# A change to a kernel

A Trainium2 kernel in raw Bass. Each change is traced through the code before it is run; then its result is given, and at the end why.

## The inputs

From the reference program:

~~~python
D_MODEL = 1024
BATCH = 1
SEQ = 1024
DEPTH = 1
N_MEM = 256
ML_HEADS = 4
ML_DIM = 1024
ML_HEAD_DIM = ML_DIM // ML_HEADS
ML_CHUNK = 128
HG_EXPAND = 128
HG_DIM = 1024
HG_HEADS = HG_DIM // HG_EXPAND
HG_VDIM = HG_DIM // HG_HEADS
HG_CHUNK = 64
X_HEADS = 4
X_HEAD_DIM = D_MODEL // X_HEADS
D_FF = 2816
CONV_W = 3
EPS = 1e-6
IN_SPLITS = (2 * ML_DIM, ML_DIM, ML_DIM, 4 * ML_HEADS,
             HG_DIM, HG_DIM, HG_DIM, HG_DIM, HG_DIM,
             D_MODEL, D_MODEL)
IN_DIM = 4 * ML_DIM + 4 * ML_HEADS + 5 * HG_DIM + 2 * D_MODEL
kernel_name = "hybrid_mlstm_hgrn2_gated_merge_encoder"
_drawn_inputs = setup_inputs
def setup_inputs(seed: int = 0) -> dict:
    key = jax.random.key(seed)
    ks = jax.random.split(key, 26)
    f32 = jnp.float32
    def nrm(k, shape, scale):
        return jax.random.normal(k, shape, f32) * scale
    def gain(k, shape):
        return 1.0 + 0.02 * jax.random.normal(k, shape, f32)
    fbias_mask = jnp.array([0.0, 1.0, 0.0, 1.0], f32)[:, None]
    ml_gate_b = (fbias_mask * jnp.linspace(3.0, 6.0, ML_HEADS, dtype=f32)[None, :])[None] \
        + nrm(ks[6], (DEPTH, 4, ML_HEADS), 0.1)
    return {
        "x": nrm(ks[0], (BATCH, SEQ, D_MODEL), 1.0),
        "mem": nrm(ks[1], (BATCH, N_MEM, D_MODEL), 1.0),
        "norm_mix_g": gain(ks[2], (DEPTH, D_MODEL)),
        "w_in": nrm(ks[3], (DEPTH, D_MODEL, IN_DIM), D_MODEL ** -0.5),
        "ml_conv_w": nrm(ks[4], (DEPTH, CONV_W, 2 * ML_DIM), CONV_W ** -0.5),
        "ml_conv_b": nrm(ks[5], (DEPTH, 2 * ML_DIM), 0.02),
        "ml_gate_b": ml_gate_b,
        "ml_norm_g": gain(ks[7], (DEPTH, ML_DIM)),
        "hg_lb": nrm(ks[8], (2, DEPTH + 1, HG_DIM), 0.1),
        "hg_norm_g": gain(ks[9], (DEPTH, HG_DIM)),
        "w_branch_m": nrm(ks[10], (DEPTH, ML_DIM, D_MODEL), ML_DIM ** -0.5),
        "w_branch_h": nrm(ks[11], (DEPTH, HG_DIM, D_MODEL), HG_DIM ** -0.5),
        "w_out": nrm(ks[12], (DEPTH, D_MODEL, D_MODEL), D_MODEL ** -0.5),
        "norm_x_g": gain(ks[13], (DEPTH, D_MODEL)),
        "norm_mem_g": gain(ks[14], (DEPTH, D_MODEL)),
        "w_q_x": nrm(ks[15], (DEPTH, D_MODEL, D_MODEL), D_MODEL ** -0.5),
        "w_kv_x": nrm(ks[16], (DEPTH, D_MODEL, 2 * D_MODEL), D_MODEL ** -0.5),
        "w_o_x": nrm(ks[17], (DEPTH, D_MODEL, D_MODEL), D_MODEL ** -0.5),
        "norm_ffn_g": gain(ks[18], (DEPTH, D_MODEL)),
        "w_up": nrm(ks[19], (DEPTH, D_MODEL, 2 * D_FF), D_MODEL ** -0.5),
        "ffn_conv_w": nrm(ks[20], (DEPTH, CONV_W, D_FF), CONV_W ** -0.5),
        "ffn_conv_b": nrm(ks[21], (DEPTH, D_FF), 0.02),
        "w_down": nrm(ks[22], (DEPTH, D_FF, D_MODEL), D_FF ** -0.5),
        "norm_final_g": gain(ks[23], (D_MODEL,)),
    }
def setup_inputs(seed=0):
    import zlib
    import numpy as np
    out = dict(_drawn_inputs(seed))
    spreads = {}
    factors = {'norm_mix_g': 3.933,
     'ml_conv_b': 64.0,
     'ml_norm_g': 21.671,
     'hg_lb': 8.0,
     'hg_norm_g': 8.0,
     'norm_x_g': 8.0,
     'norm_mem_g': 8.0,
     'norm_ffn_g': 14.424,
     'ffn_conv_b': 19.316,
     'norm_final_g': 8.441}
    for name, (base, spread) in spreads.items():
        noise = np.random.default_rng([zlib.crc32(name.encode()), seed]).standard_normal(out[name].shape)
        drawn = base * np.exp(spread * noise) if base else spread * noise
        out[name] = __import__('jax').numpy.asarray(drawn.astype(out[name].dtype))
    for name, factor in factors.items():
        out[name] = (out[name] * factor).astype(out[name].dtype)
    return out
~~~

## The kernel

This version passes the check below. Parts that the changes do not touch are left out, as marked.

~~~python
from contextlib import ExitStack
import concourse.bass as bass
from concourse import mybir
ALU = mybir.AluOpType
ACT = mybir.ActivationFunctionType
F32 = mybir.dt.float32
F32R = mybir.dt.float32r
U8 = mybir.dt.uint8
AX_X = mybir.AxisListType.X
P = 128
D = 1024
T = 1024
M = 256
KT = D // P
NT = T // P
HALF = T // 2
BC = 256
# ... lines 18 to 21 left out
LEVELS = 7
ROWS = 36
# ... lines 24 to 26 left out
class Blk:
    def __init__(self, base, i=0, step=0):
        self.base, self.i, self.step = base, i, step
        self.slot = base % 2
    def ahead(self, k):
        return Blk(self.base + k, self.i, self.step)
    def count(self, k=0):
        return self.i * self.step + (self.base + 1 + k) if self.step else self.base + 1 + k
    def slot_dmas(self):
        c = 16 * (self.base // 2 + 1)
        return self.i * (8 * self.step) + c if self.step else c
    def unit(self, u, k=0):
        c = FIRST_UNITS + 4 * (self.base - k - KV - 1) + u + 1
        return self.i * (4 * self.step) + c if self.step else c
KV = 8
# ... lines 42 to 68 left out
class Line:
    def __init__(self, eng, sem):
        self.eng, self.sem, self.n = eng, sem, 0
    def __call__(self, ins):
        self.n += 1
        ins.then_inc(self.sem, 1)
        self.eng.wait_ge(self.sem, self.n)
    def free(self, ins):
        self.n += 1
        ins.then_inc(self.sem, 1)
    def restart(self):
        self.eng.sem_clear(self.sem)
        self.n = 0
def signal(eng, ins, sem, value):
    ins.then_inc(sem, 1)
    eng.wait_ge(sem, value)
# ... lines 85 to 95 left out
def build(nc, A, out):
    x, mem = A["x"][0], A["mem"][0]
    w_in = A["w_in"][0].rearrange("(k p) n -> p k n", p=P)
    def wk(name):
        return A[name][0].rearrange("(k p) n -> p k n", p=P)
    with ExitStack() as ctx:
        def sb(name, shape, dt=F32, c=ctx):
            return c.enter_context(nc.sbuf_tensor(name, shape, dt))
        def sem(name):
            return ctx.enter_context(nc.semaphore(name))
# ... lines 106 to 115 left out
        mergedT = dram("merged_T", [D, T])
        x2_d = dram("x_after_mix", [T, D])
        x3_d = dram("x_after_attention", [T, D])
        attT_d = dram("attended_T", [D, T])
        kxT_d = dram("mem_keys_T", [D, M])
        vx_d = dram("mem_values", [M, D])
        ident = sb("ident", [P, P])
        lmask = sb("lmask", [P, LEVELS, P], U8)
        cmask = sb("cmask", [P, 2, P])
        ones = sb("ones", [P, P])
        sel8 = sb("sel8", [ROWS, 8])
# ... lines 127 to 130 left out
        colT = sb("colT", [P, 200])
        lb_raw = colT[:, 0:32].rearrange("p (d l h) -> p d l h", d=2, l=2)
        hg_g, ml_g, mcb = colT[:, 32:40], colT[:, 40:48], colT[:, 48:64]
        mcw = colT[:, 64:112].rearrange("p (w k) -> p w k", w=3)
        fcb = colT[:, 112:134]
        fcw = colT[:, 134:200].rearrange("p (w k) -> p w k", w=3)
# ... lines 137 to 146 left out
        per_hg = sb("per_hg", [P, 1])
        eps_col = sb("eps_col", [P, 1])
        gcol = sb("gcol", [P, 2])
        raw = sb("raw", [P, 2, KT * BC])
        whi = sb("whi", [P, 2, KT, BC], F32R)
        wlo = sb("wlo", [P, 2, KT, BC], F32R)
        ev = sb("ev", [P, 4, HALF])
        w4 = raw[:, :, :].rearrange("p s (k n) -> p s k n", k=KT)
        a_hi = sb("a_hi", [P, KT, T], F32R)
        with ExitStack() as c:
# ... lines 157 to 164 stand in the diff
            gf = sb("gf", [ROWS, T], F32, c)
            gm = sb("gm", [ROWS, T], F32, c)
            gbc = sb("gbc", [ROWS, T], F32, c)
            gw = sb("gw", [ROWS, 3, T], F32, c)
            greset = sb("greset", [ROWS, T], F32, c)
            gms = sb("gms", [ROWS, NT], F32, c)
            gre = sb("gre", [ROWS, NT], F32, c)
            prow = sb("prow", [P, 2, P], F32, c)
            gdec = sb("gdec", [ROWS, NT], F32, c)
            gds = sb("gds", [ROWS, NT, 8], F32, c)
            lmask_f = sb("lmask_f", [P, LEVELS, P], F32, c)
# ... lines 176 to 210 left out
        with ExitStack() as c:
            acc = sb("acc", [P, NT, D], F32, c)
            with ExitStack() as c1:
                kx = sb("kx", [P, 8, M], F32, c1)
                vx = sb("vx", [P, 2, D], F32, c1)
# ... lines 216 to 220 left out
                with ExitStack() as c2:
                    na = dict(xn=sb("xn_A", [P, XN, D], F32, c2), junk=sb("junk_A", [P, D], F32, c2), gb=sb("gb_A", [P, D], F32, c2))
            with ExitStack() as c1:
                ga = sb("ga", [P, 2, T], F32, c1)
                h_hi = sb("h_hi", [P, 2, T], F32R, c1)
                h_lo = sb("h_lo", [P, 2, T], F32R, c1)
                gfin = sb("gfin", [P, D], F32, c1)
        ps = ctx.enter_context(nc.psum_tensor("ps", [P, 8, 512], F32))
        psw = ps[:, :, :].rearrange("p b n -> p (b n)")
        const_ld, param_ld, g2_ld, ones_done, col_tr, col_ready, col_done, w_ld0 = [
# ... lines 231 to 238 stand in the diff
            sem(n) for n in ("dve_line", "pool_line", "h_qld", "h_vld", "h_sig", "h_init", "h_lv", "h_upd")]
        h_updy, h_yc, h_pred, h_diag, h_kdt, h_kd, h_u, h_s = [
            sem(n) for n in ("h_updy", "h_yc", "h_pred", "h_diag", "h_kdt", "h_kd", "h_u", "h_s")]
        h_o, h_ss, h_sq, h_rs, h_gate, h_silu, h_y, h_yt = [
            sem(n) for n in ("h_o", "h_ss", "h_sq", "h_rs", "h_gate", "h_silu", "h_y", "h_yt")]
        h_ytc, h_st, conv_rd, conv_sig, conv_st, m_kt, m_kn, m_sel = [
            sem(n) for n in ("h_ytc", "h_st", "conv_rd", "conv_sig", "conv_st", "m_kt", "m_kn", "m_sel")]
        m_sc, m_arg, m_exp, m_p, m_kw, m_qw, m_in, m_hm = [
            sem(n) for n in ("m_sc", "m_arg", "m_exp", "m_p", "m_kw", "m_qw", "m_in", "m_hm")]
        m_uf, m_ub, m_c, m_ss, m_rs, m_q_ld, m_k_ld, m_one = [
            sem(n) for n in ("m_uf", "m_ub", "m_c", "m_ss", "m_rs", "m_q_ld", "m_k_ld", "m_one")]
        m_e_ld = [sem("m_e_ld%d" % k) for k in range(2)]
        m_w_ld = [sem("m_w_ld%d" % k) for k in range(2)]
        m_og, m_y, m_yt, m_ytc, m_st, op_hi, op_lo, gt_ld0 = [
            sem(n) for n in ("m_og", "m_y", "m_yt", "m_ytc", "m_st", "op_hi", "op_lo", "gt_ld0")]
        gt_ld1, gt_sig, br_done, br_st0, br_st1, kx_ld, a_sc, a_mx = [
            sem(n) for n in ("gt_ld1", "gt_sig", "br_done", "br_st0", "br_st1", "kx_ld", "a_sc", "a_mx")]
        a_exp, a_nrm, a_tr, a_pt, a_att, a_ev, a_st, acc_ld = [
            sem(n) for n in ("a_exp", "a_nrm", "a_tr", "a_pt", "a_att", "a_ev", "a_st", "acc_ld")]
        f_conv, f_gelu, f_mul, f_hi, f_lo, f_dn, f_acc, fin_sq = [
            sem(n) for n in ("f_conv", "f_gelu", "f_mul", "f_hi", "f_lo", "f_dn", "f_acc", "fin_sq")]
        fin_rs, fin_mul, fin_st, h_sgate, h_q, h_keys, h_ksum = [
            sem(n) for n in ("fin_rs", "fin_mul", "fin_st", "h_sgate", "h_q", "h_keys", "h_ksum")]
        m_v_ld, m_o_ld = [
            sem(n) for n in ("m_v_ld", "m_o_ld")]
        a_ld = [sem("a_ld%d" % k) for k in range(KT)]
# ... lines 265 to 279 stand in the diff
                sp.dma_start(w4[:, b.slot], src).then_inc(w_ld[b.slot], 16)
            def stream(base, count, col):
                with sp.Fori(0, count // 2) as i:
                    for j in range(2):
# ... lines 284 to 301 stand in the diff
            with sp.Fori(0, 8) as i:
                for j, col in ((0, 0), (1, 2048)):
                    c = sp.snap(i * BC + col)
                    weights(Blk(B_ML + j, i, 2), w_in[:, :, at(c, BC)])
            stream(B_GATE, 8, MERGE_COL)
            wbh, wbm = wk("w_branch_h"), wk("w_branch_m")
            for j in range(4):
                weights(Blk(B_BRANCH + 2 * j), wbh[:, :, j * BC:(j + 1) * BC])
                weights(Blk(B_BRANCH + 2 * j + 1), wbm[:, :, j * BC:(j + 1) * BC])
            for b0, name in ((B_OUT, "w_out"), (B_Q, "w_q_x"), (B_O, "w_o_x")):
                for j in range(4):
                    weights(Blk(b0 + j), wk(name)[:, :, j * BC:(j + 1) * BC])
            wup = wk("w_up")
            raw_dn = raw[:, :, :].rearrange("p s (k n) -> p s k n", k=2)
            def up_weights(g, half):
                c = g.times(BC, half * FF)
                weights(g.up(half), wup[:, :, at(c if isinstance(c, int) else sp.snap(c), BC)])
            def down_weights(g, before):
                b, r = g.down(before), g.times(BC, -before * BC)
                sp.wait_ge(w_lo, b.count(-2))
                rows_ = A["w_down"][0][at(r if isinstance(r, int) else sp.snap(r), BC), :]
                sp.dma_start(raw_dn[:, b.slot], rows_.rearrange("(k p) n -> p k n", p=P)).then_inc(w_ld[b.slot], 16)
# ... lines 324 to 330 left out
            with sp.Fori(0, FF_TURNS) as i:
# ... lines 332 to 336 left out
        def _(pool):
            line = Line(pool, pool_line)
            line(pool.memset(ones[:], 1.0))
            line(pool.memset(per_ml[:], 1.0 / BC))
            line(pool.memset(per_hg[:], 1.0 / P))
            line(pool.memset(eps_col[:], EPS))
            signal(pool, pool.memset(negh[:], -0.5), ones_done, 1)
            def norm_rs(w):
                pool.wait_ge(n_sq, w + 1)
                if w >= NT:
                    pool.wait_ge(n_mul, w - NT + 1)
# ... lines 348 to 357 stand in the diff
                        A["ml_conv_w"][0].rearrange("w (k p) -> (w k) p", p=P), A["ffn_conv_b"].rearrange("a (k p) -> (a k) p", p=P),
                        A["ffn_conv_w"][0].rearrange("w (k p) -> (w k) p", p=P)):
                n = src.shape[0]
                pool.dma_start(prow[r % 112:r % 112 + n, r // 112], src).then_inc(param_ld, 16)
                r += n
            gbias = A["ml_gate_b"][0].rearrange("g h -> h g")
# ... lines 364 to 369 stand in the diff
            for d in range(2):
                pool.dma_start(gi[BWD * d:BWD * d + 4], gT[8 * d:8 * d + 4, :]).then_inc(grow_ld, 16)
                pool.dma_start(gf[BWD * d:BWD * d + 4], gT[8 * d + 4:8 * d + 8, :]).then_inc(grow_ld, 16)
            pool.wait_ge(grow_dve, 2)
            pool.dma_start(rowsD[0], gbc[:]).then_inc(rows_st, 16)
            pool.wait_ge(grow_act, 2)
            pool.dma_start(rowsD[1], gw[:, 0]).then_inc(rows_st, 16)
            pool.wait_ge(st[0], 16 * 13)
            pool.wait_ge(st[1], 16 * 12)
            pool.wait_ge(rows_st, 32)
            pool.wait_ge(grow_act, 4)
            pool.wait_ge(g_tr, 1)
            def load_q(h):
                for k in range(3):
                    r = h * P + k * D if isinstance(h, int) else pool.snap(h * P + k * D)
                    pool.dma_start(qfb[:, k], hT[at(r, P), :]).then_inc(h_qld, 16)
            def load_v(h):
                for k in range(2):
                    c = h * P + k * D if isinstance(h, int) else pool.snap(h * P + k * D)
                    pool.dma_start(vg[:, k], hN[:, at(c, P)].rearrange("(c p) n -> p c n", p=P)).then_inc(h_vld, 16)
            def hg_pool(h, last):
# ... lines 391 to 394 left out
                for c in range(2):
                    pool.wait_ge(conv_sig, h * 2 + c + 1)
                    line(pool.tensor_tensor(cv[:], cv[:], cs[:], ALU.mult))
# ... lines 398 to 400 left out
                signal(pool, pool.tensor_tensor(gv, gv, vg[:, 1], ALU.mult), h_silu, h + 1)
                pool.wait_ge(h_ss, h + 1)
                line(pool.tensor_tensor(rstd[:, 1], ss[:, 1], per_hg[:].to_broadcast([P, 8]), ALU.mult))
                line(pool.tensor_tensor(rstd[:, 1], rstd[:, 1], eps_col[:].to_broadcast([P, 8]), ALU.add))
                signal(pool, pool.tensor_tensor(rstd[:, 1], rstd[:, 1], negh[:].to_broadcast([P, 8]), ALU.pow), h_rs, h + 1)
# ... lines 406 to 409 left out
            pool.wait_ge(st[0], 16 * 21)
            pool.wait_ge(st[1], 16 * 20)
# ... lines 412 to 416 left out
            def ml_cols(j, k):
                return at(j * BC + k * D if isinstance(j, int) else pool.snap(j * BC + k * D), BC)
# ... lines 419 to 424 left out
            def load_rows(dst, kind, j, h, loaded):
                for d in range(2):
                    r = BWD * d + j if isinstance(j, int) else pool.snap(j + BWD * d)
                    o = HALF * (d ^ h)
                    pool.dma_start(dst[:, d, o:o + HALF], rowsD[kind, at(r, 1), o:o + HALF].to_broadcast([P, HALF])).then_inc(loaded, 16)
# ... lines 430 to 439 left out
            pool.wait_ge(st[0], 16 * 29)
            pool.wait_ge(st[1], 16 * 28)
            load_mv(0)
            def ml_pool(j, first, last=False):
# ... lines 444 to 446 left out
                for s in range(NT):
                    jump = NT - 1 - 2 * s
                    if s:
# ... lines 450 to 455 left out
                        pool.tensor_tensor(view(qw, s % 2 * 4 * P, [2 * P, 2], [P, 2], [1, P]),
                                           view(mq, s * P, [jump * P, 2], [T, 2], [1, P]),
                                           view(wrow, s * P, [T + jump * P, 2], [0, 2], [1, P]), ALU.mult).then_inc(m_qw, 1)
                    if s < NT - 1:
                        if s >= 2:
                            pool.wait_ge(m_ub, j * (NT - 1) + s - 1)
                        pool.tensor_tensor(kw[:, s % 2], view(kN, s * BC, [jump * BC, 2], [1, BC]),
                                           view(hcol, 2 * NT + 2 * s, [2 * jump + 1, 2], [0, BC]), ALU.mult).then_inc(m_kw, 1)
# ... lines 464 to 490 left out
            def operand_loads(dst, src, tiles, loaded):
                for k in tiles:
                    pool.dma_start(dst[:, k], src[k * P:(k + 1) * P, :]).then_inc(loaded[k], 16)
            def gate_loads(q):
                j, kind, c = q // 4, 1 - q // 2 % 2, q % 2
                r = kind * D + j * BC + c * P
# ... lines 497 to 499 left out
            operand_loads(a_raw, yT_d[D:2 * D, :], range(KT), a_ld)
            pool.wait_ge(m_st, 64)
            operand_loads(b_raw, yT_d[0:D, :], range(KT), b_ld)
            pool.wait_ge(st[0], 16 * 37)
            pool.wait_ge(st[1], 16 * 36)
# ... lines 505 to 513 left out
            for j in range(4):
                pool.dma_start(acc[:, :, j * BC:(j + 1) * BC], x[:, j * BC:(j + 1) * BC].rearrange("(t p) n -> p t n", p=P)) \
                    .then_inc(x_ld[j], 16)
            pool.wait_ge(br_done, 16)
            pool.dma_start(na["gb"][:], A["norm_x_g"].to_broadcast([P, D])).then_inc(g2_ld, 16)
            pool.dma_start(kx[:], kxT_d.rearrange("(k p) m -> p k m", p=P)).then_inc(kx_ld, 16)
            pool.dma_start(vx[:], vx_d.rearrange("(c p) n -> p c n", p=P)).then_inc(kx_ld, 16)
            for t in range(NT):
                norm_rs(10 + t)
# ... lines 523 to 527 left out
            pool.dma_start(na["gb"][:], A["norm_ffn_g"].to_broadcast([P, D])).then_inc(g2_ld, 16)
            for t in range(NT):
                norm_rs(18 + t)
            pool.wait_ge(n_lo, 26)
            pool.dma_start(gfin[:], A["norm_final_g"].rearrange("(a n) -> a n", a=1).to_broadcast([P, D])).then_inc(acc_ld, 16)
            for t in range(NT):
                pool.wait_ge(fin_sq, t + 1)
                line(pool.tensor_scalar(rstd[:, 1, t:t + 1], ss[:, 1, t:t + 1], 1.0 / D, EPS, ALU.mult, ALU.add))
                signal(pool, pool.tensor_tensor(rstd[:, 1, t:t + 1], rstd[:, 1, t:t + 1], negh[:], ALU.pow), fin_rs, t + 1)
        @block.scalar
        def _(act):
            line = Line(act, act_line)
            def split_hi(b, sem=None, value=None):
                act.wait_ge(w_ld[b.slot], b.slot_dmas())
                if sem is not None:
                    act.wait_ge(sem, value)
                elif b.step or b.base >= KV + 3:
                    act.wait_ge(unit_done, b.ahead(-2).unit(3))
                elif b.base >= 2:
                    act.wait_ge(unit_done, FIRST_UNITS if b.base == KV + 2 else b.base - 1)
                signal(act, act.activation(whi[:, b.slot], w4[:, b.slot], ACT.Copy), w_hi, b.count())
            def unit_out(b, u):
                act.wait_ge(unit_done, b.unit(u))
# ... lines 551 to 558 stand in the diff
                    src = acc[:, t]
                if w >= NT:
                    act.wait_ge(n_rs, w - NT + 1)
                signal(act, act.activation(bufs["junk"][:], src, ACT.Square,
                                           accum_out=ss[:, 0, w % NT:w % NT + 1]), n_sq, w + 1)
            def norm_hi(w, t, hi):
                act.wait_ge(n_tr, w + 1)
                b0 = (4 + 2 * (w % 2)) * 512
                signal(act, act.activation(hi[:, :, t * P:(t + 1) * P],
                                           psw[:, b0:b0 + D].rearrange("p (k t) -> p k t", k=KT), ACT.Copy), n_hi, w + 1)
            def kv_out(n):
                act.wait_ge(unit_done, n + 1)
                if n >= 2:
                    act.wait_ge(kv_st[n % 2], 16 * (n // 2))
                signal(act, act.activation(ev[:, n % 2], ps[:, n % 2], ACT.Copy), ev_done, n + 1)
                dst = kxT_d[n * BC:(n + 1) * BC, :] if n < 4 else vx_d[:, (n - 4) * BC:(n - 3) * BC]
# ... lines 575 to 595 stand in the diff
                signal(act, act.activation(ev[0:16, u], ps[0:16, u], ACT.Copy), ev_done, KV + 1 + u)
            act.dma_start(gT.rearrange("g (u n) -> g u n", u=2), ev[0:16, 0:2]).then_inc(st[0], 16)
            def raw_block(b, dst, stores):
                split_hi(b.ahead(1))
                for c in range(2):
                    if stores[c] is not None:
                        act.wait_ge(st[c], stores[c])
                    for u in (2 * c, 2 * c + 1):
                        unit_out(b, u)
                    dst(c)
            def put_t(t, row):
                def go(c):
                    r = row + c * P if isinstance(row, int) else row[c]
                    act.dma_start(t[at(r, P), :].rearrange("p (u n) -> p u n", u=2), ev[:, 2 * c:2 * c + 2]).then_inc(st[c], 16)
                return go
            def put_n(t, col):
                def go(c):
                    act.dma_start(t[c * 512:(c + 1) * 512, at(col, BC)].rearrange("(j p) n -> p j n", p=P),
                                  ev[:, 2 * c:2 * c + 2].rearrange("p u (j n) -> p (u j) n", n=BC)).then_inc(st[c], 16)
# ... lines 615 to 630 left out
            for b in range(2):
                ins = act.activation(qc[:, 12 * b:12 * b + 12],
                                     view(ps, (4 + b) * 512, [ROWS, 12], [BWD, 2], [1, 4]), ACT.Copy)
                line.free(ins)
            line(act.activation(decb[:].rearrange("p c d h -> p (c d h)"), ps[:, 6, 0:64], ACT.Copy))
# ... lines 636 to 649 left out
            def hg_act(h, step, last=False):
# ... lines 651 to 653 left out
                row = act.snap(h * P + D) if step else D
# ... lines 655 to 678 left out
                for l in range(1, LEVELS):
                    level_keys(l)
                    if l in (1, 3, 5):
                        u = l // 2
                        if u != 1:
                            act.wait_ge(st[u // 2], h * 16 + 16 * (21 - u // 2))
# ... lines 685 to 729 left out
            def ml_act(j, step, last=False):
# ... lines 731 to 734 left out
                def gate_unit(k):
                    blk, u = b[k // 4], k % 4
                    c = u // 2
                    if u % 2 == 0:
                        act.wait_ge(st[c], j * 32 + 16 * (29 - c + k // 4))
                    act.wait_ge(unit_done, blk.unit(u))
                    signal(act, act.activation(ev[:, u], ps[:, u % 2], ACT.Copy), ev_done, blk.unit(u))
                    if u % 2:
                        act.dma_start(mgT[at(rowg[k // 4][c], P), :].rearrange("p (u n) -> p u n", u=2),
                                      ev[:, 2 * c:2 * c + 2]).then_inc(st[c], 16)
# ... lines 745 to 800 left out
            for n in range(8):
# ... lines 802 to 808 left out
                for c in range(2):
                    act.wait_ge(gt_ld[q % 2], 16 * (q // 2 + 1))
                    signal(act, act.activation(gt[:, q % 2], gt[:, q % 2], ACT.Sigmoid), gt_sig, q + 1)
                    if n == 0:
                        act.wait_ge(st[c], 16 * (37 - c))
# ... lines 814 to 834 left out
            for j in range(X_HEADS):
# ... lines 836 to 864 left out
                else:
                    for d in range(2):
                        signal(act, act.activation(a_hi[:, KT - 2 + d], psw[:, 2048 + d * D:2048 + (d + 1) * D], ACT.Copy),
                               op_hi, 4 * KT - 1 + d)
            for n in range(4):
                split_hi(Blk(B_O + n + 1))
            norm_act(18)
            def split_down(g, before):
                split_hi(g.down(before), unit_done, g.unit(before == 0, 3))
            def split_up(g, half, offset=0):
                n = g.g + offset
                if half == 0:
                    split_hi(g.up(0, offset), unit_done, g.unit(n != 1, 3, offset - 1))
                elif n < 2:
                    split_hi(g.up(1, offset), unit_done, g.unit(1, 3, offset - 1))
                else:
                    split_hi(g.up(1, offset), f_dn, g.times(16, 16 * (offset - 1)))
            def ff_act(g, last=False):
                split_up(g, 1)
                for half in range(2):
                    if half and g.g:
                        split_down(g, 1)
                    for u in range(4):
# ... lines 888 to 894 left out
                        signal(act, act.activation(ev[:, u], ps[:, u], ACT.Copy), ev_done, g.unit(half, u))
# ... lines 896 to 905 left out
                signal(act, act.activation(h_hi[:], ga[:], ACT.Copy), f_hi, g.times(1, 1))
# ... lines 907 to 912 left out
            for t in range(NT):
                act.wait_ge(f_acc, 16 * (NFF - 1) + 2 * t + 2)
                signal(act, act.activation(ga[:, t % 2], acc[:, t], ACT.Square, accum_out=ss[:, 1, t:t + 1]), fin_sq, t + 1)
            for t in range(NT):
                act.wait_ge(fin_mul, t + 1)
                act.dma_start(out[0, t * P:(t + 1) * P, :], acc[:, t]).then_inc(fin_st, 16)
            act.wait_ge(fin_st, 16 * NT)
        @block.vector
        def _(dve):
            line = Line(dve, dve_line)
            def split_lo(b):
                dve.wait_ge(w_hi, b.count())
                signal(dve, dve.tensor_tensor(wlo[:, b.slot], w4[:, b.slot], whi[:, b.slot], ALU.subtract), w_lo, b.count())
            def norm_mul(w, bufs):
# ... lines 927 to 956 stand in the diff
            signal(dve, dve.tensor_tensor(lb_raw[:, :, 1], lb_raw[:, :, 0], lb_raw[:, :, 1], ALU.subtract), col_done, 1)
            for k in range(4):
                split_lo(Blk(B_HGT + k + 1))
                if k == 0:
                    dve.wait_ge(grow_ld, 64)
                    for d in range(2):
                        r = slice(BWD * d, BWD * d + 4)
                        line.free(dve.tensor_scalar(gi[r], gi[r], gate_bias[r, 0:1], None, ALU.add))
                        line(dve.tensor_scalar(gf[r], gf[r], gate_bias[r, 1:2], None, ALU.add))
                    signal(dve, dve.scalar_tensor_tensor(gw[:, 0], gf[:], -1.0, gf[:], ALU.mult, ALU.min), grow_dve, 1)
                if k == 1:
                    dve.wait_ge(grow_act, 1)
                    line(dve.scalar_tensor_tensor(gf[:], gf[:], 0.0, gw[:, 1], ALU.min, ALU.subtract))
                    F_, B_ = slice(0, 4), slice(BWD, BWD + 4)
                    line.free(dve.tensor_tensor_scan(gm[F_], gf[F_], gi[F_], 0.0, ALU.add, ALU.max))
                    line.free(dve.tensor_tensor_scan(gm[B_, ::-1], gf[B_, ::-1], gi[B_, ::-1], 0.0, ALU.add, ALU.max))
                    line.free(dve.tensor_tensor_scan(gbc[F_], greset[F_], gf[F_], 0.0, ALU.mult, ALU.add))
                    line(dve.tensor_tensor_scan(gbc[B_, ::-1], greset[B_, ::-1], gf[B_, ::-1], 0.0, ALU.mult, ALU.add))
                    line(dve.tensor_tensor(gi[:], gi[:], gbc[:], ALU.subtract))
                    line(dve.tensor_tensor(gbc[:], gbc[:], gm[:], ALU.subtract))
                    line.free(dve.tensor_copy(gms[F_, 1:NT], gm[F_, P - 1:T - P:P]))
                    line.free(dve.tensor_copy(gms[B_, 0:NT - 1], gm[B_, P::P]))
                    line.free(dve.tensor_copy(gre[F_], gbc[F_, P - 1::P]))
                    line(dve.tensor_copy(gre[B_], gbc[B_, 0::P]))
                    c3 = lambda a: a.rearrange("p (c t) -> p c t", c=NT)
                    bc = lambda a: a[:].rearrange("p (c o) -> p c o", o=1).to_broadcast([ROWS, NT, P])
                    line.free(dve.tensor_tensor(c3(gw[:, 0]), c3(gbc[:]), bc(gms), ALU.add))
                    line.free(dve.tensor_tensor(c3(gw[:, 2]), c3(gi[:]), bc(gre), ALU.add))
                    line.free(dve.tensor_scalar(gw[:, 1], gm[:], -1.0, None, ALU.mult))
                    signal(dve, dve.tensor_tensor(gdec[:], gre[:], gms[:], ALU.add), grow_dve, 2)
                if k == 2:
                    dve.wait_ge(grow_act, 2)
                    signal(dve, dve.tensor_tensor(gds[:], gdec[:].rearrange("p (c o) -> p c o", o=1).to_broadcast([ROWS, NT, 8]),
                                                  sel8[:].rearrange("p (o h) -> p o h", o=1).to_broadcast([ROWS, NT, 8]), ALU.mult),
                           grow_dve, 3)
            with dve.Fori(2, 6) as i:
                for j in range(2):
                    split_lo(Blk(B_HGT + j + 1, i, 2))
            with dve.Fori(0, 3) as i:
                for j in range(2):
                    split_lo(Blk(B_HGN + j + 1, i, 2))
            def conv(x_, y_, w_, k):
                if k == 0:
                    return dve.tensor_scalar(y_[:, 0:T], x_[:, 0:T], w_[1], w_[3], ALU.mult, ALU.add)
                if k == 1:
                    return dve.scalar_tensor_tensor(y_[:, 1:T], x_[:, 0:T - 1], w_[0], y_[:, 1:T], ALU.mult, ALU.add)
                return dve.scalar_tensor_tensor(y_[:, 0:T - 1], x_[:, 1:T], w_[2], y_[:, 0:T - 1], ALU.mult, ALU.add)
            lvl = lambda l: (fkd, 0) if l == 0 else (tot, level_tot(l))
            def hg_start(h):
                line.free(dve.tensor_copy(lb_h[:, 0], lb[:, :, at(h, 1)].rearrange("p d o -> p (d o)")))
                line(dve.tensor_copy(lb_h[:, 1], lb_rest[:, :, at(h, 1)].rearrange("p d o -> p (d o)")))
                dve.wait_ge(h_sgate, h + 1)
                for d in range(2):
                    line(dve.tensor_scalar(fkd[:, d], qfb[:, 2 - d], lb_h[:, 1, 1 - d:2 - d], lb_h[:, 0, 1 - d:2 - d], ALU.mult, ALU.add))
                for d in range(2):
                    line(dve.tensor_scalar(Y[:, d], fkd[:, 1 - d], -1.0, 1.0, ALU.mult, ALU.add))
                for l in range(LEVELS):
                    (a, o), n = lvl(l), T >> l
                    ins = dve.tensor_tensor(view(tot, level_tot(l + 1), [1, n]), view(a, o, [2, n]), view(a, o + 1, [2, n]), ALU.mult)
# ... lines 1016 to 1021 left out
            def hg_dve(h, step, last=False):
# ... lines 1023 to 1035 left out
                def update(l):
# ... lines 1037 to 1043 left out
                    dve.tensor_tensor(view(X, 0, *dims), view(X, 0, *dims),
                                      view(a, o + 1, [nb_ - 1, 2], [2, nb_ // 2], [0, hh]), ALU.mult).then_inc(h_upd, 1)
# ... lines 1046 to 1055 left out
                for l in range(LEVELS):
                    update(l)
                    b0 = 2048 + ((l + 1) % 2) * D
                    dve.wait_ge(col_ready, 1)
# ... lines 1060 to 1223 left out
            def natural_add(b0, q0):
                for n in range(4):
# ... lines 1226 to 1228 left out
                    for u in range(4):
                        dve.wait_ge(unit_done, Blk(b0 + n).unit(u))
                        a = acc[:, 2 * u:2 * u + 2, n * BC:(n + 1) * BC]
                        dve.tensor_tensor(a, a, ps[:, u].rearrange("p (j n) -> p j n", n=BC), ALU.add).then_inc(res_add, 1)
# ... lines 1233 to 1309 left out
        def _(pe):
# ... lines 1311 to 1316 left out
            def half_T(b, u, part, op):
# ... lines 1318 to 1323 left out
                for k in ks:
                    for q, (sw, mw) in enumerate(((0, 0), (0, 1), (1, 0))):
                        ins = pe.matmul(ps[:, u], W[sw][:, b.slot, k, c * P:(c + 1) * P], op[mw][:, k, t * HALF:(t + 1) * HALF],
# ... lines 1327 to 1329 left out
            def first_T(b, op, o0):
                pe.wait_ge(w_lo, b.count())
                for k in range(KT):
                    pe.wait_ge(op_lo, o0 + k + 1)
                    for u in range(4):
# ... lines 1335 to 1337 left out
                        for q, (sw, mw) in enumerate(((0, 0), (0, 1), (1, 0))):
                            ins = pe.matmul(ps[:, u], W[sw][:, b.slot, k, c * P:(c + 1) * P], op[mw][:, k, t * HALF:(t + 1) * HALF],
# ... lines 1340 to 1342 left out
            def half_N(b, u, part, op, o0=None):
# ... lines 1344 to 1348 left out
                for k in range(KT):
                    if o0 is not None and u == part == 0:
                        pe.wait_ge(op_lo, o0 + k + 1)
                    for q, (sw, mw) in enumerate(((0, 0), (0, 1), (1, 0))):
                        ins = pe.matmul(ps[:, u, part * BC:(part + 1) * BC], op[sw][:, k, t * P:(t + 1) * P], W[mw][:, b.slot, k],
# ... lines 1354 to 1357 left out
                for u in range(4):
                    fn(b, u, 0, op)
                    fn(b, u, 1, op)
            opA, opB = (a_hi, a_lo), (b_hi, b_lo)
            def norm_tr(w, bufs):
                pe.wait_ge(n_mul, w + 1)
                if w >= 2:
                    pe.wait_ge(n_lo, w - 1)
                b0 = (4 + 2 * (w % 2)) * 512
                slot = w % 2 if w < 10 else (w - 10) % NT % XN
# ... lines 1368 to 1378 stand in the diff
                for c in range(2):
                    for k in range(KT):
                        for q, (sw, mw) in enumerate(((0, 0), (0, 1), (1, 0))):
                            if n < 4:
                                l_, r_ = W[sw][:, n % 2, k, c * P:(c + 1) * P], opA[mw][:, k, 0:M]
                            else:
# ... lines 1385 to 1402 stand in the diff
                        ins = pe.matmul(ps[:, u], W[sw][:, KV % 2, k, 0:P], opA[mw][:, k, u * HALF:(u + 1) * HALF],
                                        start=k == 0 and q == 0, stop=k == KT - 1 and q == 2)
                ins.then_inc(unit_done, 1)
            for k in range(4):
                if k == 3:
                    pe.wait_ge(grow_dve, 3)
                    for q in range(3):
                        for c in range(NT):
                            i = q * NT + c
                            o = (4 + i // 12) * 512 + (i % 12) * ROWS
                            src = gw[:, 1 + q] if q < 2 else gi
                            pe.transpose(psw[:, o:o + ROWS], src[:, c * P:(c + 1) * P], ident[0:ROWS, 0:ROWS])
                    pe.matmul(ps[:, 6, 0:64], ones[0:ROWS, :], gds[:].rearrange("p c h -> p (c h)"), start=True, stop=True).then_inc(g_tr, 1)
# ... lines 1416 to 1422 left out
            def hg_pe(h, step):
                bT, bN = Blk(B_ML, h, step), Blk(B_ML + 1, h, step)
                chunk = lambda t, c: t[:, c * P:(c + 1) * P]
                pair = lambda k, c: psw[:, 2048 + k * D + c * P:2048 + k * D + (c + 1) * P]
# ... lines 1427 to 1456 left out
                for d in range(2):
                    pe.wait_ge(h_pred, h * LEVELS + LEVELS - 1 + d)
                    for c in range(NT):
                        ins = pe.transpose(pair(d, c), Y[:, d, c * P:(c + 1) * P], ident[:])
# ... lines 1461 to 1673 left out
def _constants(np):
# ... lines 1675 to 1682 left out
    sel8 = np.zeros((ROWS, 8), np.float32)
    for j in range(ML_HEADS):
        onehot[j, j] = onehot[BWD + j, j] = 1.0
        sel8[j, j] = sel8[BWD + j, ML_HEADS + j] = 1.0
# ... lines 1687 to 1703 left out
~~~

## The check

Each version is built for the chip and then run in the instruction-level simulator with its race detector on. The run must end, and the outputs must be finite and agree with the reference within bounds. A version can fail by a data race, a semaphore race, a deadlock, NaN or inf, wrong values, a read of memory that it has not written, or a refusal by the build. The simulator fills memory that was never written with NaN and refuses most reads of bytes that still belong to an earlier tile.

## Change 1, to the kernel above

~~~diff
--- before.py
+++ after.py
@@ -157,8 +157,8 @@
             a_raw = sb("a_raw", [P, KT, T], F32, c)
         a_lo = sb("a_lo", [P, KT, T], F32R)
         def norm_bufs(tag, c):
-            return dict(xt=sb("xt" + tag, [P, 2, D], F32, c), xn=sb("xn" + tag, [P, 2, D], F32, c),
-                        junk=sb("junk" + tag, [P, D], F32, c), gb=sb("gb" + tag, [P, D], F32, c))
+            return dict(xt=sb("xt" + tag, [P, 4, D], F32, c), xn=sb("xn" + tag, [P, 2, D], F32, c),
+                        junk=sb("junk" + tag, [P, D], F32, c), gb=sb("gb" + tag, [P, 2, D], F32, c))
         with ExitStack() as c:
             nb = norm_bufs("_0", c)
             gi = sb("gi", [ROWS, T], F32, c)
@@ -231,8 +231,9 @@
             sem(n) for n in ("const_ld", "param_ld", "g2_ld", "ones_done", "col_tr", "col_ready", "col_done", "w_ld0")]
         w_ld1, w_hi, w_lo, unit_done, ev_done, st0, st1, kv_st0 = [
             sem(n) for n in ("w_ld1", "w_hi", "w_lo", "unit_done", "ev_done", "st0", "st1", "kv_st0")]
-        kv_st1, nld0, nld1, g_ld, n_sq, n_rs, n_mul, n_tr = [
-            sem(n) for n in ("kv_st1", "nld0", "nld1", "g_ld", "n_sq", "n_rs", "n_mul", "n_tr")]
+        kv_st1, id_ld, g_ld, n_sq, n_rs, n_mul, n_tr = [
+            sem(n) for n in ("kv_st1", "id_ld", "g_ld", "n_sq", "n_rs", "n_mul", "n_tr")]
+        nld = [sem("nld%d" % k) for k in range(4)]
         n_hi, n_lo, grow_ld, grow_dve, grow_act, g_tr, rows_st, act_line = [
             sem(n) for n in ("n_hi", "n_lo", "grow_ld", "grow_dve", "grow_act", "g_tr", "rows_st", "act_line")]
         dve_line, pool_line, h_qld, h_vld, h_sig, h_init, h_lv, h_upd = [
@@ -265,15 +266,12 @@
         b_ld = [sem("b_ld%d" % k) for k in range(KT)]
         x_ld = [sem("x_ld%d" % k) for k in range(4)]
         res_add = sem("res_add")
-        w_ld, st, kv_st, nld = (w_ld0, w_ld1), (st0, st1), (kv_st0, kv_st1), (nld0, nld1)
+        w_ld, st, kv_st = (w_ld0, w_ld1), (st0, st1), (kv_st0, kv_st1)
         gt_ld, br_st = (gt_ld0, gt_ld1), (br_st0, br_st1)
         block = ctx.enter_context(nc.Block())
         NORM0 = [("mem", t) for t in range(2)] + [("x", t) for t in (2, 3, 4, 5, 6, 7, 0, 1)]
         @block.sync
         def _(sp):
-            for t, name in ((ident, "c_ident"), (lmask_f, "c_lmask"), (cmask, "c_cmask"),
-                            (sel8, "c_sel8"), (greset, "c_reset")):
-                sp.dma_start(t[:], A[name]).then_inc(const_ld, 16)
             def weights(b, src):
                 if b.step or b.base >= 2:
                     sp.wait_ge(w_lo, b.count(-2))
@@ -284,18 +282,28 @@
                         c = sp.snap(i * (2 * BC) + (col + j * BC))
                         weights(Blk(base + j, i, 2), w_in[:, :, at(c, BC)])
             w_kv = wk("w_kv_x")
-            for w, (name, t) in enumerate(NORM0):
-                if w == 0:
-                    sp.dma_start(nb["gb"][:], A["norm_mem_g"].to_broadcast([P, D])).then_inc(g_ld, 16)
-                if w == 2:
-                    sp.wait_ge(n_mul, 2)
-                    sp.dma_start(nb["gb"][:], A["norm_mix_g"].to_broadcast([P, D])).then_inc(g_ld, 16)
-                if w >= 2:
-                    sp.wait_ge(n_mul, w - 1)
+            def rows_in(w):
+                name, t = NORM0[w]
+                if w >= 4:
+                    sp.wait_ge(n_mul, w - 3)
                 src = mem if name == "mem" else x
-                sp.dma_start(nb["xt"][:, w % 2], src[t * P:(t + 1) * P, :]).then_inc(nld[w % 2], 16)
-                if w >= 1 and w - 1 < KV:
-                    weights(Blk(w - 1), w_kv[:, :, (w - 1) * BC:w * BC])
+                sp.dma_start(nb["xt"][:, w % 4], src[t * P:(t + 1) * P, :]).then_inc(nld[w % 4], 16)
+            def kv_weights(n):
+                weights(Blk(n), w_kv[:, :, n * BC:(n + 1) * BC])
+            rows_in(0)
+            sp.dma_start(ident[:], A["c_ident"]).then_inc(id_ld, 16)
+            sp.dma_start(nb["gb"][:, 0], A["norm_mem_g"].to_broadcast([P, D])).then_inc(g_ld, 16)
+            kv_weights(0)
+            rows_in(1)
+            kv_weights(1)
+            rows_in(2)
+            sp.dma_start(nb["gb"][:, 1], A["norm_mix_g"].to_broadcast([P, D])).then_inc(g_ld, 16)
+            rows_in(3)
+            for t, name in ((lmask_f, "c_lmask"), (cmask, "c_cmask"), (sel8, "c_sel8"), (greset, "c_reset")):
+                sp.dma_start(t[:], A[name]).then_inc(const_ld, 16)
+            for w in range(4, len(NORM0)):
+                rows_in(w)
+                kv_weights(w - 2)
             weights(Blk(KV), w_in[:, :, GATE_COL:GATE_COL + BC])
             stream(B_HGT, 12, HG_T_COL)
             stream(B_HGN, 8, HG_N_COL)
@@ -348,10 +356,6 @@
                 r = rstd[:, 0, w % NT:w % NT + 1]
                 line(pool.tensor_scalar(r, ss[:, 0, w % NT:w % NT + 1], 1.0 / D, EPS, ALU.mult, ALU.add))
                 signal(pool, pool.tensor_tensor(r, r, negh[:], ALU.pow), n_rs, w + 1)
-            norm_rs(0)
-            norm_rs(1)
-            for t in (gi, gf, gm, gbc, gms, gre):
-                line(pool.memset(t[:], 0.0))
             r = 0
             for src in (A["hg_lb"].rearrange("d l (h p) -> (d l h) p", p=P), A["hg_norm_g"].rearrange("a (k p) -> (a k) p", p=P),
                         A["ml_norm_g"].rearrange("a (k p) -> (a k) p", p=P), A["ml_conv_b"].rearrange("a (k p) -> (a k) p", p=P),
@@ -364,6 +368,10 @@
             for d in range(2):
                 pool.dma_start(gate_bias[BWD * d:BWD * d + 4, :], gbias[:, 2 * d:2 * d + 2],
                                allow_slow_non_contiguous=True).then_inc(param_ld, 16)
+            for w in range(2):
+                norm_rs(w)
+            for t in (gi, gf, gm, gbc, gms, gre):
+                line(pool.memset(t[:], 0.0))
             for w in range(2, len(NORM0)):
                 norm_rs(w)
             pool.wait_ge(st[0], 16)
@@ -551,8 +559,8 @@
                 signal(act, act.activation(ev[:, u], ps[:, u], ACT.Copy), ev_done, b.unit(u))
             def norm_sq(w, bufs):
                 if w < 10:
-                    act.wait_ge(nld[w % 2], 16 * (w // 2 + 1))
-                    src = bufs["xt"][:, w % 2]
+                    act.wait_ge(nld[w % 4], 16 * (w // 4 + 1))
+                    src = bufs["xt"][:, w % 4]
                 else:
                     t = (w - 10) % NT
                     act.wait_ge(res_add, 16 * ((w - 10) // NT) + 12 + t // 2 + 1)
@@ -575,21 +583,23 @@
                 act.dma_start(dst.rearrange("(c p) m -> p c m", p=P),
                               ev[:, n % 2].rearrange("p (c m) -> p c m", c=2)).then_inc(kv_st[n % 2], 16)
             norm_sq(0, nb)
-            for w, (name, t) in enumerate(NORM0):
+            norm_sq(1, nb)
+            norm_hi(0, 0, a_hi)
+            split_hi(Blk(0))
+            norm_sq(2, nb)
+            norm_hi(1, 1, a_hi)
+            split_hi(Blk(1))
+            act.wait_ge(col_tr, 1)
+            line.free(act.activation(colT[:, 0:112], ps[:, 3, 0:112], ACT.Copy))
+            signal(act, act.activation(colT[:, 112:200], ps[:, 3, P:P + 88], ACT.Copy), col_ready, 1)
+            for w in range(2, len(NORM0)):
                 if w + 1 < len(NORM0):
                     norm_sq(w + 1, nb)
-                if w == 2:
-                    act.wait_ge(col_tr, 1)
-                    line.free(act.activation(colT[:, 0:112], ps[:, 0, 0:112], ACT.Copy))
-                    signal(act, act.activation(colT[:, 112:200], ps[:, 0, P:P + 88], ACT.Copy), col_ready, 1)
-                    split_hi(Blk(0))
-                    split_hi(Blk(1))
-                if w >= 2:
-                    kv_out(w - 2)
-                    split_hi(Blk(w))
+                kv_out(w - 2)
+                split_hi(Blk(w))
                 if w == 8:
                     act.wait_ge(unit_done, KV)
-                norm_hi(w, t, a_hi)
+                norm_hi(w, NORM0[w][1], a_hi)
             for u in range(2):
                 act.wait_ge(unit_done, KV + 1 + u)
                 act.wait_ge(kv_st[u], 64)
@@ -927,30 +937,33 @@
                 dve.wait_ge(n_rs, w + 1)
                 if w in (0, 2):
                     dve.wait_ge(g_ld, 16 if w == 0 else 32)
+                gb = bufs["gb"][:, w // 2 > 0] if w < 10 else bufs["gb"][:]
                 if w in (10, 18):
                     dve.wait_ge(g2_ld, 16 if w == 10 else 32)
-                src = bufs["xt"][:, w % 2] if w < 10 else acc[:, (w - 10) % NT]
+                src = bufs["xt"][:, w % 4] if w < 10 else acc[:, (w - 10) % NT]
                 slot, first = (w % 2, 0) if w < 10 else ((w - 10) % NT % XN, 10 + (w - 10) // NT * NT)
                 if w >= first + (2 if w < 10 else XN):
                     dve.wait_ge(n_tr, w - (2 if w < 10 else XN) + 1)
                 signal(dve, dve.scalar_tensor_tensor(bufs["xn"][:, slot], src, rstd[:, 0, w % NT:w % NT + 1],
-                                                     bufs["gb"][:], ALU.mult, ALU.mult), n_mul, w + 1)
+                                                     gb, ALU.mult, ALU.mult), n_mul, w + 1)
             def norm_lo(w, t, hi, lo):
                 dve.wait_ge(n_hi, w + 1)
                 b0 = (4 + 2 * (w % 2)) * 512
                 signal(dve, dve.tensor_tensor(lo[:, :, t * P:(t + 1) * P], psw[:, b0:b0 + D].rearrange("p (k t) -> p k t", k=KT),
                                               hi[:, :, t * P:(t + 1) * P], ALU.subtract), n_lo, w + 1)
             norm_mul(0, nb)
-            for w, (name, t) in enumerate(NORM0):
+            norm_mul(1, nb)
+            norm_lo(0, 0, a_hi, a_lo)
+            split_lo(Blk(0))
+            norm_mul(2, nb)
+            norm_lo(1, 1, a_hi, a_lo)
+            split_lo(Blk(1))
+            for w in range(2, len(NORM0)):
                 if w + 1 < len(NORM0):
                     norm_mul(w + 1, nb)
-                if w == 2:
-                    split_lo(Blk(0))
-                    split_lo(Blk(1))
-                if w >= 2:
-                    split_lo(Blk(w))
-                norm_lo(w, t, a_hi, a_lo)
-            dve.wait_ge(const_ld, 80)
+                split_lo(Blk(w))
+                norm_lo(w, NORM0[w][1], a_hi, a_lo)
+            dve.wait_ge(const_ld, 64)
             dve.wait_ge(param_ld, 144)
             line(dve.tensor_copy(lmask[:], lmask_f[:]))
             dve.wait_ge(col_ready, 1)
@@ -1368,11 +1381,10 @@
                 for k in range(KT):
                     ins = pe.transpose(psw[:, b0 + k * P:b0 + (k + 1) * P], bufs["xn"][:, slot, k * P:(k + 1) * P], ident[:])
                 ins.then_inc(n_tr, 1)
-            pe.wait_ge(const_ld, 80)
+            pe.wait_ge(id_ld, 16)
             def kv(n):
                 if n == 0:
                     pe.wait_ge(n_lo, 2)
-                    pe.wait_ge(col_ready, 1)
                 pe.wait_ge(w_lo, n + 1)
                 if n >= 2:
                     pe.wait_ge(ev_done, n - 1)
@@ -1385,18 +1397,19 @@
                                 l_, r_ = opA[sw][:, k, c * P:(c + 1) * P], W[mw][:, n % 2, k]
                             ins = pe.matmul(ps[:, n % 2, c * BC:(c + 1) * BC], l_, r_, start=k == 0 and q == 0, stop=k == KT - 1 and q == 2)
                 ins.then_inc(unit_done, 1)
-            for w in range(len(NORM0)):
+            norm_tr(0, nb)
+            norm_tr(1, nb)
+            pe.wait_ge(param_ld, 144)
+            pe.wait_ge(ones_done, 1)
+            pe.transpose(ps[:, 3, 0:112], prow[0:112, 0], ident[0:112, 0:112])
+            pe.transpose(ps[:, 3, P:P + 88], prow[0:88, 1], ident[0:88, 0:88]).then_inc(col_tr, 1)
+            for w in range(2, len(NORM0)):
+                kv(w - 2)
                 norm_tr(w, nb)
-                if w == 1:
-                    pe.wait_ge(param_ld, 144)
-                    pe.wait_ge(ones_done, 1)
-                    pe.transpose(ps[:, 0, 0:112], prow[0:112, 0], ident[0:112, 0:112])
-                    pe.transpose(ps[:, 0, P:P + 88], prow[0:88, 1], ident[0:88, 0:88]).then_inc(col_tr, 1)
-                if w >= 2:
-                    kv(w - 2)
             pe.wait_ge(n_lo, len(NORM0))
             pe.wait_ge(w_lo, KV + 1)
             pe.wait_ge(ev_done, KV)
+            pe.wait_ge(col_ready, 1)
             for u in range(2):
                 for k in range(KT):
                     for q, (sw, mw) in enumerate(((0, 0), (0, 1), (1, 0))):
~~~

### Trace

1. The diff in order.
- `norm_bufs`: `xt` goes from 2 to 4 row slots and `gb` from one row to two, `[P, 2, D]`.
- Semaphores: `nld0`/`nld1` become a list of four, `id_ld` is new, and the unpack has 7 names for 7 strings.
- Sync: constants move later, `ident` gets `id_ld`, a `rows_in`/`kv_weights` schedule is written out, and both gains load early on `g_ld`.
- Pool: parameter DMAs move before `norm_rs(0)`, `norm_rs(1)` and the memsets.
- Scalar: `norm_sq` uses `w % 4`; the first two norms are peeled; the column copy reads bank 3 instead of bank 0.
- Vector: `norm_mul` selects a `gb` row and `w % 4`; peeled order; `const_ld` 80 becomes 64.
- Tensor: waits `id_ld`; `kv(w - 2)` precedes `norm_tr(w)`; column transposes go to bank 3; the `col_ready` wait moves to after the loop.

2. Space. Growth is 8 KiB (`xt`) plus 4 KiB (`gb`) per partition. Printed outer tensors are 122,880 B for `raw`, `whi`, `wlo`, `ev`, `a_hi`, `a_lo`, plus about 3,800 B of small ones. The norm scope is 36,864 + 32,768 + 4,960 = 74,592 B. That makes about 201,300 B against about 212,992 B usable, with some declarations left out. The unprinted ones cannot be added, and the visible margin is about 11 KiB.

3. `xt` slots. `rows_in(w)` for `w >= 4` waits `n_mul >= w - 3`. For w=4, `n_mul >= 1` means `norm_mul(0)` has read slot 0; `norm_sq(0)` preceded it through `n_sq` and `n_rs`. For w=9, `n_mul >= 6` covers `norm_mul(5)` on slot 1. `norm_sq` waits `16 * (w // 4 + 1)`: w=0 gives 16 on `nld[0]`, w=4 gives 32, w=8 gives 48. Each reissue follows a `norm_mul` that depends on the previous wait, so only one DMA is outstanding per `nld` semaphore. Closed.

4. Weights. `kv_weights` runs for n = 0, 1, then `w - 2` = 2..7, eight blocks. Blocks 0 and 1 have no wait (`b.step` is 0, `b.base < 2`). Block 2 waits `w_lo >= 1`; block 7 waits `w_lo >= 6`; `Blk(KV)` waits 7. Each `w_ld` slot is reloaded only after the preceding split, so a wait for 32 on `w_ld[0]` cannot mix with block 0.

5. Does the new order deadlock? Scalar: `norm_sq(0)`, `norm_sq(1)`, `norm_hi(0)`, which needs `n_tr >= 1`, which needs `n_mul >= 1`, which needs `n_rs` and `g_ld`. `split_hi(Blk(0))` needs only its load. Vector then has `norm_lo(0)`, `split_lo(Blk(0))`, and `norm_mul(2)` needing `n_rs >= 3`, fed by `norm_sq(2)` after `split_hi(Blk(0))`. Tensor issues `norm_tr(0)`, `norm_tr(1)`, then waits `param_ld >= 144`: seven `prow` loads plus two `gate_bias` loads, 9 x 16. These are now issued before Pool's norm waits. `kv(0)` needs `n_lo >= 2` and `w_lo >= 1`, both supplied before Scalar reaches `kv_out(0)`.
At w=8 Scalar waits `unit_done >= 8`; Tensor must run `norm_tr(8)` and `kv(7)`, which need `n_lo >= 7`, `w_lo >= 8` and `ev_done >= 6`, all from trips up to w=7. `split_hi(Blk(8))` needs `unit_done >= 7`, from `kv(6)`. No cycle.

6. Overwriting `a_hi` columns 0 to 255: `norm_hi(8)` comes after `unit_done >= KV`, and `norm_lo(8)` follows `n_hi >= 9`, so the mem operands are still intact for `kv(7)`.

7. PSUM. `kv` uses banks 0 and 1, norms use 4 to 7, the column transposes bank 3. Scalar reads bank 3 only after `col_tr`; no printed early writer touches it, and the Tensor engine waits `col_ready` before going on after the loop. No bank is shared by two engines there.

8. Constants. `ident` has its own semaphore, waited to 16, its only DMA. Four remain on `const_ld`, waited to 64 in total, which is sound for several in flight because the total is required. Vector waits this before `lmask_f`.

9. Gains. Is the wait on `g_ld` still attributable to the first gain? Removed from Sync: `sp.wait_ge(n_mul, 2)` before the second gain load. Now the sequence is:
`sp.dma_start(nb["gb"][:, 0], ...).then_inc(g_ld, 16)`, `kv_weights(0)`, `rows_in(1)`, `kv_weights(1)`, `rows_in(2)`, `sp.dma_start(nb["gb"][:, 1], ...).then_inc(g_ld, 16)`.
By steps 3 and 4, none of the calls between contains a wait: `rows_in(1)` and `rows_in(2)` have `w < 4`, blocks 0 and 1 skip theirs. So both gain DMAs can be in flight together, 16 increments each on one semaphore.

10. The reader is `dve.wait_ge(g_ld, 16 if w == 0 else 32)`. For w=0 it accepts 16. The Trainium skill's DMA page states that a DMA's 16 counts come from up to 16 independently finishing engines, that completion is not FIFO per issuing engine, and that two DMAs in flight sharing one semaphore can satisfy a first-DMA threshold with the second's increments. Here, for example, 12 counts from `gb[:, 0]` and 4 from `gb[:, 1]` give 16, and `norm_mul(0)` reads `gb[:, 0]` with part not landed. Separate destination rows remove the overwrite hazard but not the counting hazard. Does an earlier wait on Vector close it? `n_rs >= 1` follows `nld[0]`, which concerns only row load 0. Nothing orders the second DMA's issue after the wait for 16. The wait for 32 at w=2 is a total and is sound.

11. Other new points. `bufs["gb"][:, w // 2 > 0]` indexes by a Python bool: w=0,1 gives 0, w≥2 gives 1, matching the mem and mix gains, provided the builder takes a bool as an integer. The later `na` path keeps `bufs["gb"][:]`. Pool's reordering is harmless: `prow` regions are fully loaded (112 and 88 rows), and the `gi`/`gf` memsets complete before their later DMAs.

12. Weighing. Buffers, banks and waits elsewhere close. The shared `g_ld` with two outstanding DMAs and an intermediate threshold of 16 is ambiguous from the program's structure, since no wait separates the issues. A detector of semaphore orderings should object at this wait, before any value is compared. The data race on `gb[:, 0]` is a consequence of the same fault; the bool index is a minor build risk. The forecast is a semaphore race on `g_ld`.

Verdict before the run: it fails with a semaphore race (chance of passing: 8 in 100).

### Result

The version failed with a semaphore race.

~~~text
SemaphoreRace: DVE (I-3386) waits for semaphore $118 g_ld >= 16, which can be met by SP (I-54) (incremented it to 16) and also by SP (I-59) (incremented it to 32): on hardware the wait may pass after either.
~~~

## Trying a fix

Steps 9 and 10 found this fault. DVE (I-3386) is `norm_mul(0)` accepting `g_ld >= 16`; SP (I-54) and SP (I-59), reaching 16 and 32, are the loads of `gb[:, 0]` and `gb[:, 1]`. The second needs a separate count; `nld[2]` can supply it as a total of two loads.

~~~diff
--- before.py
+++ after.py
@@ -298,5 +298,5 @@
             kv_weights(1)
             rows_in(2)
-            sp.dma_start(nb["gb"][:, 1], A["norm_mix_g"].to_broadcast([P, D])).then_inc(g_ld, 16)
+            sp.dma_start(nb["gb"][:, 1], A["norm_mix_g"].to_broadcast([P, D])).then_inc(nld[2], 16)
             rows_in(3)
             for t, name in ((lmask_f, "c_lmask"), (cmask, "c_cmask"), (sel8, "c_sel8"), (greset, "c_reset")):
@@ -560,5 +560,5 @@
             def norm_sq(w, bufs):
                 if w < 10:
-                    act.wait_ge(nld[w % 4], 16 * (w // 4 + 1))
+                    act.wait_ge(nld[w % 4], 16 * (w // 4 + 1 + (w % 4 == 2)))
                     src = bufs["xt"][:, w % 4]
                 else:
@@ -936,6 +936,8 @@
             def norm_mul(w, bufs):
                 dve.wait_ge(n_rs, w + 1)
-                if w in (0, 2):
-                    dve.wait_ge(g_ld, 16 if w == 0 else 32)
+                if w == 0:
+                    dve.wait_ge(g_ld, 16)
+                if w == 2:
+                    dve.wait_ge(nld[2], 32)
                 gb = bufs["gb"][:, w // 2 > 0] if w < 10 else bufs["gb"][:]
                 if w in (10, 18):
~~~

`g_ld` now has one DMA. Row load 2 and gain 1 share `nld[2]`, but both readers wait for the total 32; row load 6 is issued only after `n_mul >= 3`, and `norm_sq(6)` waits for 48. Neither early load waits for compute, so no deadlock follows. No semaphore or buffer is added. The remaining risk is a second fault in the reordered prologue that the first one hid; its printed counts close. Chance of passing: 88 in 100.

The patched version passed the check.

The run confirms that `g_ld >= 16` now has one source and that sharing `nld[2]` passes. It was not run on a chip. The patch cures the fault but adds more order than needed: `norm_sq(2)` on Scalar, which reads no gain, now also waits for `gb[:, 1]`. With that, the Vector wait for 32 is already implied through `n_rs`. Both early gain loads stay.

## Why change 1 failed

A wait for the first of several DMAs on one semaphore is sound if the later ones' increments are ordered after the wait, or after the increments that it counts. With neither order it can pass on a mixture of counts, and must instead ask for the total or have a semaphore of its own. In the passing kernel `sp.wait_ge(n_mul, 2)` held back the second gain load until `norm_mul(0)`, which holds the wait for 16, and `norm_mul(1)` had run.

That the wait can be met by either load comes from the message, and that two DMAs in flight on one semaphore can fill each other's count comes from the Trainium skill's DMA page. A chip could multiply by a gain row not fully loaded (not run).

The trace in hindsight. The forecast was right. Steps 9 and 10 decided it. The last sentence of step 7 is too wide as written: Tensor writes bank 3 and Scalar reads it, so the bank is shared, but `col_tr` and `col_ready` order the two. The recounts hold: 122,880 B and 74,592 B in step 2, nine parameter loads making 144, and `n_mul >= 6` at w=9. The 12 + 4 split in step 10 is an illustration, not a measurement. Step 2 rested on left-out declarations and step 7 on "no printed early writer". Step 3's one outstanding DMA per `nld` semaphore describes the failing version; in the patched version `nld[2]` may have two, and its waits ask for the total. The patched version keeps the enlarged buffers, the bank 3 transposes, the reordered engines and the index `w // 2 > 0`, and passes the check, which settles those doubts for the check only.

To carry over. When a change removes a wait between two DMAs that increment the same semaphore, check whether any reader still waits for less than their combined count; such a wait needs an order that puts the uncounted increments after it or after the counted ones, or the full total, or a semaphore that the other DMA does not increment.
